# Two adaptively normalised gated layers, convolution then spatial mixing, with split-precision matmuls

A Trainium2 kernel in raw Bass, and a series of changes to it. Each change is traced through the code, then its result is given.

The sync engine streams weight blocks of 128 by 1024 values into the four slots of `raw`; each block raises `landed` for its slot, and a slot is refilled once `consumed` shows that its old block has been used. For each weight block the scalar engine writes the F32R high part into `w_hi`, the vector engine writes the remainder `raw` minus `w_hi` into `w_lo`, and the tensor engine forms the products high by high, high by low and low by high. A trip of the layer-A loop handles twelve blocks, eight of weights and four of modulation columns; the vector engine folds the latter into `acc` straight from `raw`. The counting semaphores `hi_cut`, `consumed` and `blocks` order these engines, and `blocks` tells the scalar engine when a slot of `w_hi` and `w_lo` is free again. Normalisation statistics, the convolution, the gates and the residual update run on the scalar, vector and Pool engines between the matmuls; the tensor engine sums the squares over the partitions.

## The inputs

The reference program's inputs, by name, type and shape:

~~~text
x: float32 [1, 512, 1024]
c: float32 [1, 1024]
norm_g: float32 [2, 1024]
w_mod: float32 [2, 1024, 3072]
b_mod: float32 [2, 3072]
a_w_in: float32 [1, 1024, 8192]
a_w_conv: float32 [1, 2048, 3]
a_w_out: float32 [1, 2048, 1024]
b_w_in: float32 [1, 1024, 6144]
b_ln_g: float32 [1, 2048]
b_ln_b: float32 [1, 2048]
b_w_s: float32 [1, 8, 128, 128]
b_b_s: float32 [1, 8, 128]
b_w_out: float32 [1, 2048, 1024]
final_g: float32 [1024]
~~~

## The kernel

This version passes the check below. Parts that the changes do not touch are left out, as marked.

~~~python
from contextlib import ExitStack
import numpy as np
import concourse.bass as bass
from concourse import mybir
F32 = mybir.dt.float32
F32R = mybir.dt.float32r
ACT = mybir.ActivationFunctionType
ALU = mybir.AluOpType
P = 128
D = 1024
S = 512
E = 2048
KD = D // P
KE = E // P
NCH = S // P
HALF = S // 2
EPS = 1e-6
SLOT = 1024
RING = 4
N_RSQRT = 6
X_STEPS = KD + 2 + 1
SQUARES = KD + 2
SQ_STEPS = 1 + 6 + 2
SQ_START = 5
DIRECT = (3, 5)
FREE = 2
WARM = (15, 3, 12)
WARM_END = 8
LEAD = 3
PAIRS = KE // 2
DPAIRS = KD // 2
W_AOUT = 8 * PAIRS
W_BV = W_AOUT + 4 * DPAIRS
W_BUZ = W_BV + 16
W_BOUT = W_BUZ + 4 * PAIRS
W_END = W_BOUT + 4 * DPAIRS
Q_END = 4 * DPAIRS + 4 * PAIRS + W_END
Q_MINUS_W = Q_END - W_END
START_ORDER = (["s0"] * 4 + [0] + ["s1"] * 4 + [2, 1] + ["s2"] * 4 + [3] + ["s3"] * 4
               + [5, 4, "m0", 6, "m1", 7, "m2", "m3", 8, 9, 10])
S_AT = [[q for q, what in enumerate(START_ORDER) if what == f"s{kp}"] for kp in range(4)]
CUT_ORDER = [what for what in START_ORDER if not isinstance(what, str)]
Q_START = len(START_ORDER)
A_ORDER = ["m0", 0, 1, "m1", 2, 3, "m2", 4, "m3", 5, 6, 7]
A_MOD_AT = [A_ORDER.index(f"m{k}") for k in range(4)]
A_W_AT = [A_ORDER.index(k) for k in range(8)]
A_Q0 = Q_START - len(A_ORDER)
C_NORM = 0
C_BMOD = C_NORM + 2 * KD
C_C = C_BMOD + 6 * KD
C_LNG = C_C + KD
C_LNB = C_LNG + KE
C_FG = C_LNB + KE
C_CONV = C_FG + KD
N_COL = C_CONV + 3 * KE
def build(nc, stream, xt, cols_d, wst_d, bs_d, out):
    ctx = ExitStack()
    with ctx:
        def sb(name, shape, dt=F32):
            return ctx.enter_context(nc.sbuf_tensor(name, shape, dt))
        def sem(name):
            return ctx.enter_context(nc.semaphore(name))
        raw = sb("raw", [P, RING, SLOT])
        w_hi = sb("w_hi", [P, RING, SLOT], F32R)
        w_lo = sb("w_lo", [P, RING, SLOT], F32R)
        x = sb("x", [P, KD, S])
        h_hi = sb("h_hi", [P, KD, S], F32R)
# ... lines 68 to 77 left out
        ssum = sb("ssum", [P, S])
        term = sb("term", [P, 2, P])
        acc = sb("acc", [P, 2, S])
        cols = sb("cols", [P, N_COL])
# ... lines 82 to 93 left out
        pp = [ctx.enter_context(nc.psum_tensor(f"pp{b}", [P, S], F32)) for b in range(4)]
        p_aux = ctx.enter_context(nc.psum_tensor("p_aux", [P, 4, S], F32))
        p_small, p_rstd = p_aux[:, 0, :], p_aux[:, 1, :]
        p_pair = [p_aux[:, 2 + u, :] for u in range(2)]
        landed = [sem(f"landed{j}") for j in range(RING)]
        consumed = sem("consumed")
        hi_cut = sem("hi_cut")
        blocks = sem("blocks")
        cols_in, x_in, ws_in, bs_in = sem("cols_in"), [sem(f"x_in{k}") for k in range(4)], sem("ws_in"), sem("bs_in")
        consts = sem("consts")
        sc_ready = sem("sc_ready")
        acc_used = sem("acc_used")
        ws_hi_cut, ws_cut = sem("ws_hi_cut"), sem("ws_cut")
        rs_summed = sem("rs_summed")
        sq_ready = sem("sq_ready")
        sq_odd = sem("sq_odd")
        direct_done = sem("direct_done")
        sq_added = sem("sq_added")
        stat_sum, var_ready, power_ready = sem("stat_sum"), sem("var_ready"), sem("power_ready")
        half_done = sem("half_done")
        diag_ready, rstd_bc = sem("diag_ready"), sem("rstd_bc")
        rstd_copied = sem("rstd_copied")
        amp_ready = sem("amp_ready")
        h_scaled = sem("h_scaled")
        h_made, h_hi_cut, h_cut = sem("h_made"), sem("h_hi_cut"), sem("h_cut")
        cg_ready, xh_used, sz_ready, bg_used = sem("cg_ready"), sem("xh_used"), sem("sz_ready"), sem("bg_used")
        y_cut = sem("y_cut")
        x_updated = sem("x_updated")
        v_gelu, v_cut = sem("v_gelu"), sem("v_cut")
        u_gelu = sem("u_gelu")
        vn_cut, sv_done, sv_used = sem("vn_cut"), sem("sv_done"), sem("sv_used")
        z_silu = sem("z_silu")
        out_ready, out_sent = sem("out_ready"), sem("out_sent")
        dve_step = sem("dve_step")
        def q_round(q):
            return 16 * (q // RING + 1)
        ALL = slice(0, S)
        halves = [slice(0, HALF), slice(HALF, S)]
        def x_squared(k):
            return tmp[:, k, :] if k < 4 else (rs_bc, bs_bc)[k // 2 - 2][:, S * (k % 2):S * (k % 2 + 1)]
        def last_bank(layer, half):
            return 2 * ((layer + 1 + half) % 2)
        def v_bank(st):
            return pp[(st + 2) % 4]
        p_half = [p_rstd, p_pair[0]]
        free_at_start = {"act": [sz_ready, u_gelu, z_silu], "pe": [sv_done, blocks],
                         "dve": [bg_used, y_cut, x_updated, v_cut]}
        block = ctx.enter_context(nc.Block())
        @block.sync
        def _(sp):
            sp.dma_start(cols[:, :], cols_d[:, :]).then_inc(cols_in, 16)
            for k in range(4):
                sp.dma_start(x[:, 2 * k:2 * k + 2, :], xt[:, 2 * k:2 * k + 2, :]).then_inc(x_in[k], 16)
            for q in range(RING):
                sp.dma_start(raw[:, q, :], stream[q, :, :]).then_inc(landed[q], 16)
            with sp.Fori(1, Q_END // RING) as r:
                for j in range(RING):
                    sp.wait_ge(consumed, RING * r + (j - RING + 1))
                    sp.dma_start(raw[:, j, :], stream[RING * r + j, :, :]).then_inc(landed[j], 16)
            for n in range(KD):
                half, k = n // DPAIRS, 2 * (n % DPAIRS)
                sp.wait_ge(out_ready, 2 * n + 2)
                at = slice(HALF * half, HALF * (half + 1))
                sp.dma_start(out[:, k:k + 2, at], x[:, k:k + 2, at]).then_inc(out_sent, 16)
            sp.wait_ge(out_sent, 16 * KD)
        @block.gpsimd
        def _(pool):
            pool.memset(ident[:, :], 0.0).then_inc(consts, 1)
            pool.memset(ones[:, :], 1.0).then_inc(consts, 1)
            pool.wait_ge(consts, 2)
            pool.affine_select(out=ident[:, :], in_=ident[:, :], compare_op=ALU.not_equal, fill=1.0, base=0,
                               pattern=[[-1, P]], channel_multiplier=1).then_inc(consts, 1)
            pool.memset(minus_half[:, :], -0.5).then_inc(consts, 1)
            pool.wait_ge(consts, 4)
            for n, k in enumerate((3, 5)):
                pool.wait_ge(sq_ready, k + 1)
                if n:
                    pool.wait_ge(sq_odd, n)
                pool.tensor_tensor(work[:, 0, :], work[:, 0, :] if n else x_squared(1), x_squared(k),
                                   ALU.add).then_inc(sq_odd, 1)
            for k in range(N_RSQRT):
                pool.wait_ge(var_ready, k + 1)
                pool.tensor_tensor(rstd[:, :], variance[:, :], minus_half[:, :], ALU.pow).then_inc(power_ready, 1)
                if k == 0:
                    pool.wait_ge(rstd_copied, 1)
                    for kp in range(1, DPAIRS + 2):
                        if kp > 1:
                            kt = 2 * kp - 3
                            pool.wait_ge(h_hi_cut, kt + 1)
                            pool.wait_ge(h_cut, kt)
                            pool.tensor_tensor(h_lo[:, kt, :], tmp[:, kt % 4, :], h_hi[:, kt, :].bitcast(F32),
                                               ALU.subtract).then_inc(h_cut, 1)
                        for kt in (2 * kp, 2 * kp + 1):
                            if kt < KD:
                                if kt >= 4:
                                    pool.wait_ge(h_cut, kt - 3)
                                pool.tensor_tensor(tmp[:, kt % 4, :], x[:, kt, :], work[:, 1, :],
                                                   ALU.mult).then_inc(h_scaled, 1)
                if k in (0, 2):
                    pool.wait_ge(stat_sum, k + 1)
                    pool.memset(ssum[:, :], 0.0).then_inc(sq_added, 1)
        @block.scalar
        def _(act):
            for s in free_at_start["act"]:
                act.sem_inc(s, FREE)
            def cut_hi(w, slot, land, first=False):
                act.wait_ge(landed[slot[1]], land)
                if not first:
                    act.wait_ge(blocks, 2 * w - (2 * LEAD - FREE))
                act.activation(w_hi[:, slot[0], :], raw[:, slot[1], :], ACT.Copy).then_inc(hi_cut, 1)
            def cut_hi_start(w):
                q = START_ORDER.index(w)
                cut_hi(w, (w % 4, q % 4), q_round(q), first=w < LEAD)
            def cut_hi_late(n, s):
                w = s + LEAD
                cut_hi(4 * n + w, (w % 4, w % 4), 16 * (n + Q_MINUS_W // 4 + w // 4 + 1))
            def h_tiles(layer, done, tiles, at):
                for k in tiles:
                    act.wait_ge(h_scaled, done + k + 1)
                    act.activation(tmp[:, k % 4, at], tmp[:, k % 4, at], ACT.Identity,
                                   scale=amp[:, KD * layer + k:KD * layer + k + 1],
                                   bias=mod[:, 3 * KD * layer + k:3 * KD * layer + k + 1]).then_inc(h_made, 1)
                    act.wait_ge(h_made, done + k + 1)
                    act.activation(h_hi[:, k, at], tmp[:, k % 4, at], ACT.Copy).then_inc(h_hi_cut, 1)
            act.wait_ge(cols_in, 16)
            act.activation(silu_c[:, :], cols[:, C_C:C_C + KD], ACT.Silu).then_inc(sc_ready, 1)
            for k in range(KD):
                act.wait_ge(x_in[k // 2], 16)
                act.activation(x_squared(k), x[:, k, :], ACT.Square).then_inc(sq_ready, 1)
            for kp, before, after in ((0, [0], [2]), (1, [1], []), (2, [3], [5]), (3, [4], [6])):
                if kp == 0:
                    act.wait_ge(consts, 3)
                    act.wait_ge(power_ready, 1)
                    act.wait_ge(sq_added, SQ_START)
                    for st in range(2):
                        ins = act.activation(work[:, 0, P * st:P * (st + 1)], ident[:, :], ACT.Copy,
                                             scale=rstd[:, st:st + 1])
                    ins.then_inc(diag_ready, 1)
                    cut_hi_start(0)
                    act.wait_ge(h_scaled, 2)
                    act.activation(work[:, 1, :], p_rstd[:, :], ACT.Copy).then_inc(rstd_copied, 1)
                if kp:
                    for w in before:
                        cut_hi_start(w)
                act.wait_ge(amp_ready, kp + 1)
                h_tiles(0, 0, (2 * kp, 2 * kp + 1), ALL)
                for w in after:
                    cut_hi_start(w)
            act.dma_start(rs_bc[:, :], wst_d[:, :]).then_inc(ws_in, 16)
            act.dma_start(bs_bc[:, :], bs_d[:, :]).then_inc(bs_in, 16)
            for u in range(2):
                act.wait_ge(blocks, FREE + 9)
                act.wait_ge(h_cut, KD)
                act.activation(tmp[:, 2 + u, :], pp[u][:, :], ACT.Copy).then_inc(cg_ready, 1)
            cut_hi_start(7)
            cut_hi_start(8)
            for u in range(2):
                act.wait_ge(blocks, FREE + 10 + u + 1)
                act.activation(tmp[:, u, :], p_pair[u][:, :], ACT.Silu).then_inc(sz_ready, 1)
            cut_hi_start(9)
            cut_hi_start(10)
            with act.Fori(1, PAIRS) as i:
                for s in range(8):
                    q = A_Q0 + A_W_AT[s]
                    cut_hi(8 * i + (s + LEAD), ((s + LEAD) % 4, q % 4), 48 * i + q_round(q))
                    if s == 2:
                        act.wait_ge(y_cut, 2 * i + FREE)
                        for u in range(2):
                            act.wait_ge(blocks, 16 * i + (FREE + 2 + u + 1))
                            act.activation(tmp[:, 2 + u, :], pp[u][:, :], ACT.Copy).then_inc(cg_ready, 1)
                    if s == 6:
                        for u in range(2):
                            act.wait_ge(blocks, 16 * i + (FREE + 10 + u + 1))
                            act.activation(tmp[:, u, :], pp[u][:, :], ACT.Silu).then_inc(sz_ready, 1)
            def square_x(layer, j):
                for u in range(2):
                    act.wait_ge(x_updated, 2 * j + (X_STEPS * layer + FREE + u + 2))
                    act.wait_ge(sq_added, 2 * j + (SQ_START + SQ_STEPS * layer + 1))
                    act.activation(tmp[:, 2 + u, :], x[:, bass.ds(2 * j + u, 1), :], ACT.Square).then_inc(sq_ready, 1)
            def square_half(layer, half):
                for u in range(2):
                    act.wait_ge(x_updated, X_STEPS * layer + FREE + 1 + 6 + 2 * half + u + 1)
                    if half == 1:
                        act.wait_ge(stat_sum, 2 * layer + 2)
                    act.activation(work[:, 1, HALF * u:HALF * (u + 1)], x[:, 6 + u, halves[half]],
                                   ACT.Square).then_inc(sq_ready, 1)
            act.wait_ge(ws_in, 16)
            act.activation(ws[:, :, 0, :], rs_bc[:, :].rearrange("q (h p) -> q h p", p=P),
                           ACT.Copy).then_inc(ws_hi_cut, 1)
            act.wait_ge(consts, 3)
            act.activation(ones_r[:, :], ones[:, :], ACT.Copy).then_inc(ws_hi_cut, 1)
            with act.Fori(0, DPAIRS - 1) as j:
                for s in range(4):
                    cut_hi_late(j + W_AOUT // 4, s)
                square_x(0, j)
            act.wait_ge(rs_summed, 1)
            for n in range(2):
                act.activation(rs_bc[:, n * S:(n + 1) * S], p_pair[n][:, :], ACT.Copy).then_inc(sv_used, 1)
            last = W_AOUT // 4 + DPAIRS - 1
            cut_hi_late(last, 0)
# ... lines 294 to 306 left out
            def v_gelus(c, sts, wait):
                for st in sts:
                    act.wait_ge(*wait(st))
                    act.activation(tmp[:, st, :], v_bank(st)[:, :], ACT.Gelu).then_inc(v_gelu, 1)
# ... lines 311 to 314 left out
            v_gelus(0, (2, 3), lambda st: (blocks, FREE + 2 * W_BV + 6 + st - 1))
            with act.Fori(1, 4) as c:
                for s in range(4):
                    cut_hi_late(c + W_BV // 4, s)
                act.wait_ge(v_cut, 4 * c + FREE)
                v_gelus(c, range(NCH), lambda st: (blocks, 8 * c + (FREE + 2 * W_BV + 6 + st // 2 + 1)))
            with act.Fori(0, PAIRS) as i:
                for s in range(4):
                    cut_hi_late(i + W_BUZ // 4, s)
# ... lines 324 to 329 left out
                for u in range(2):
                    act.wait_ge(blocks, 8 * i + (FREE + 2 * W_BUZ + 6 + u + 1))
                    act.activation(tmp[:, u, :], pp[u][:, :], ACT.Silu).then_inc(z_silu, 1)
            with act.Fori(0, DPAIRS - 1) as j:
                for s in range(4):
                    cut_hi_late(j + W_BOUT // 4, s)
# ... lines 336 to 340 left out
        def _(pe):
            for s in free_at_start["pe"]:
                pe.sem_inc(s, FREE)
            def unit(out, stationary, rhs_hi, rhs_lo, kts, first, last):
                for n, kt in enumerate(kts):
                    hi, lo = stationary(n)
                    pe.matmul(out, hi, rhs_hi(kt), start=first and n == 0, stop=False)
                    pe.matmul(out, hi, rhs_lo(kt), start=False, stop=False)
                    mm = pe.matmul(out, lo, rhs_hi(kt), start=False, stop=last and n == len(kts) - 1)
                return mm
            def weights(ring, u, width=256):
                return lambda n: tuple(a[:, ring, width * n + P * u:width * n + P * (u + 1)] for a in (w_hi, w_lo))
            def rows(a, at=ALL):
                return lambda kt: a[:, kt, at]
            def keep_clock(n):
                for _ in range(n):
                    pe.matmul(pp[3][:, 0:P], ones[:, :], ones[:, :], start=True, stop=True)
            def mod_columns(pairs, used, begun=False):
                pe.wait_ge(consumed, used)
                for col, parts in pairs:
                    for n, part in enumerate(parts):
                        mm = pe.matmul(p_small[:, col:col + 1], part, ones[:, 0:1], start=n == 0 and not begun,
                                       stop=n == len(parts) - 1, skip_group_check=begun)
                mm.then_inc(acc_used, 1)
            def group_columns(n, used):
                mod_columns([(2 * n + t, [acc[:, n, P * t:P * (t + 1)]]) for t in range(2)], used)
            def half_sums(layer, half):
                pe.wait_ge(sq_added, SQ_START + SQ_STEPS * layer + 1 + 6 + half + 1)
                for st in range(2):
                    pe.matmul(p_half[half][:, st:st + 1], ssum[:, HALF * half + P * st:HALF * half + P * (st + 1)],
                              ones[:, 0:1], start=st == 0, stop=False, skip_group_check=True)
                pe.wait_ge(sq_ready, KD + SQUARES * layer + 6 + 2 * half + 2)
                for st in range(2):
                    mm = pe.matmul(p_half[half][:, st:st + 1], work[:, 1, HALF + P * st:HALF + P * (st + 1)],
                                   ones[:, 0:1], start=False, stop=True, skip_group_check=True)
                mm.then_inc(stat_sum, 1)
            def broadcast(out, n, at):
                pe.wait_ge(diag_ready, n)
                pe.matmul(out, ones[:, :], work[:, 0, at], start=True, stop=True).then_inc(rstd_bc, 1)
            def start_columns(kp):
                mod_columns([(4 * kp + t, [acc[:, kp % 2, P * t:P * (t + 1)]]) for t in range(4)], S_AT[kp][3] + 1,
                            begun=kp == 0)
            def direct_columns():
                for n, kt in enumerate(DIRECT):
                    q = S_AT[0][kt // 2]
                    pe.wait_ge(landed[q % 4], q_round(q))
                    for t in range(4):
                        at = S * (kt % 2) + P * t
                        mm = pe.matmul(p_small[:, t:t + 1], raw[:, q % 4, at:at + P], silu_c[:, kt:kt + 1],
                                       start=n == 0 and t == 0, stop=False, skip_group_check=True)
                    mm.then_inc(direct_done, 1)
# ... lines 392 to 404 left out
            for kp in range(4):
                w = (0, 1, 3, 4)[kp]
                pe.wait_ge(consumed, START_ORDER.index(w) + 1)
                def part(b, u, n, stationary, moving, start, stop):
                    at = slice(S * n + P * (2 * b + u), S * n + P * (2 * b + u + 1))
                    return pe.matmul(pp[2 * b + u][:, :], stationary[:, w % 4, at], moving[:, 2 * kp + n, :],
                                     start=start, stop=stop)
                for n in range(2):
                    k = 2 * kp + n
                    if k == 0:
                        pe.wait_ge(h_hi_cut, 1)
                        for s in (w_hi, w_lo):
                            for b in range(2):
                                for u in range(2):
                                    part(b, u, n, s, h_hi, s is w_hi, False)
                    pe.wait_ge(h_cut, k + 1)
                    for b in range(2):
                        for u in range(2):
                            if k:
                                part(b, u, n, w_hi, h_hi, False, False)
                                part(b, u, n, w_lo, h_hi, False, False)
                            mm = part(b, u, n, w_hi, h_lo, False, k == KD - 1)
                        if n == 1:
# ... lines 428 to 430 left out
                w = (2, 5)[kp // 2]
                pe.wait_ge(consumed, START_ORDER.index(w) + 1)
                for u in range(2):
                    for n in range(2):
# ... lines 435 to 441 left out
            for w in (6, 7):
                pe.wait_ge(consumed, START_ORDER.index(w) + 1)
                for u in range(2):
                    unit(pp[2 + u][:, :], weights(w % 4, u), rows(h_hi), rows(h_lo), range(4 * (w - 6), 4 * (w - 5)),
# ... lines 446 to 449 left out
            with pe.Fori(1, PAIRS) as i:
                for s in range(8):
                    q = A_Q0 - 12 + A_W_AT[s + 8 - LEAD] if s < LEAD else A_Q0 + A_W_AT[s - LEAD]
                    pe.wait_ge(consumed, 12 * i + (q + 1))
                    if s == 0:
                        pe.wait_ge(sz_ready, 2 * i + FREE)
# ... lines 456 to 467 left out
            def out_slot(layer, w0, j, s):
                pe.wait_ge(consumed, 4 * j + (w0 + s + Q_MINUS_W + 1))
                pe.wait_ge(y_cut, KE * layer + 4 * (s + 1) + FREE)
            def out_product(layer, w0, j):
                for s in range(4):
                    out_slot(layer, w0, j, s)
                    for u in range(2):
                        if s == 0:
                            pe.wait_ge(x_updated, 2 * j + (X_STEPS * layer + FREE + u))
                        unit(pp[2 * layer + u][:, :], weights(s, u), rows(y_hi), rows(y_lo),
                             range(4 * s, 4 * s + 4), s == 0, s == 3).then_inc(blocks, 1)
# ... lines 479 to 507 left out
            def v_tile(st, s, n):
                kt = 2 * s + n
                left_hi, left_lo = (a[:, kt, P * st:P * (st + 1)] for a in (h_hi, h_lo))
                right_hi, right_lo = (a[:, s, S * n:S * (n + 1)] for a in (w_hi, w_lo))
                pe.matmul(v_bank(st)[:, :], left_hi, right_hi, start=kt == 0, stop=False)
                pe.matmul(v_bank(st)[:, :], left_hi, right_lo, start=False, stop=False)
                return pe.matmul(v_bank(st)[:, :], left_lo, right_hi, start=False, stop=kt == KD - 1)
            for half in range(2):
# ... lines 516 to 519 left out
                for s in range(4):
                    pe.wait_ge(consumed, W_BV + s + Q_MINUS_W + 1)
                    for n in range(2):
                        pe.wait_ge(h_cut, KD * (1 + half) + 2 * s + n + 1)
# ... lines 524 to 534 left out
            with pe.Fori(1, 4) as c:
                for s in range(4):
                    pe.wait_ge(consumed, 4 * c + (W_BV + s + Q_MINUS_W + 1))
                    for st in range(NCH):
                        if s == 0:
# ... lines 540 to 545 left out
            with pe.Fori(0, PAIRS) as i:
                for s in range(4):
                    pe.wait_ge(consumed, 4 * i + (W_BUZ + s + Q_MINUS_W + 1))
                    if s == 0:
                        pe.wait_ge(u_gelu, 2 * i + FREE)
# ... lines 551 to 580 left out
        def _(dve):
# ... lines 582 to 585 left out
            def step(ins):
                ins.then_inc(dve_step, 1)
                at[0] = at[0] + 1
                return at[0]
            def after(n):
                dve.wait_ge(dve_step, n)
            def loop(start, end, steps, body):
                base = at[0]
                with dve.Fori(start, end) as i:
                    at[0] = i * steps + (base - start * steps)
                    body(i)
                at[0] = base + (end - start) * steps
            def f32(ap):
                return ap.bitcast(F32)
            def cut_lo(n, slot):
                dve.wait_ge(hi_cut, n)
                dve.tensor_tensor(w_lo[:, slot[0], :], raw[:, slot[1], :], f32(w_hi[:, slot[0], :]),
                                  ALU.subtract).then_inc(consumed, 1)
            def cut_lo_start(w):
                cut_lo(CUT_ORDER.index(w) + 1, (w % 4, START_ORDER.index(w) % 4))
            def cut_lo_late(n, s):
                w = s + LEAD
                cut_lo(4 * n + (w + 1), (w % 4, w % 4))
            start_at = [None, 0]
            def start_tile(kp, kt):
                q, n = S_AT[kp][kt // 2], kt % 2
                a, w = acc[:, kp % 2, :], raw[:, q % 4, S * n:S * (n + 1)]
                if n == 0:
                    dve.wait_ge(landed[q % 4], q_round(q))
                if kt:
                    dve.wait_ge(*start_at)
                    ins = dve.scalar_tensor_tensor(out=a, in0=w, scalar=silu_c[:, kt:kt + 1], in1=a,
                                                   op0=ALU.mult, op1=ALU.add)
                else:
                    ins = dve.tensor_scalar(a, w, silu_c[:, kt:kt + 1], None, ALU.mult)
                if n == 0:
                    start_at[:] = dve_step, step(ins)
                else:
                    ins.then_inc(consumed, 1)
                    start_at[:] = consumed, q + 1
            def release(n):
                dve.wait_ge(direct_done, n + 1)
                dve.sem_inc(consumed, 1)
            def start_tiles(kp, *kts):
                for kt in kts:
                    start_tile(kp, kt)
            def mod_slot(rq, land, half, buf, used, wait_acc=None):
# ... lines 633 to 635 left out
                if half:
                    dve.wait_ge(consumed, used)
                for n in range(4):
                    kt = 4 * half + n
                    w = raw[:, rq, 256 * n:256 * (n + 1)]
                    a = acc[:, buf, 0:256]
                    if kt == 0:
                        ins = dve.tensor_scalar(a, w, silu_c[:, kt:kt + 1], None, ALU.mult)
                    else:
                        if n:
                            after(at[0])
                        ins = dve.scalar_tensor_tensor(out=a, in0=w, scalar=silu_c[:, kt:kt + 1], in1=a,
                                                       op0=ALU.mult, op1=ALU.add)
                    if n < 3:
                        step(ins)
                    else:
                        ins.then_inc(consumed, 1)
            def add_squares(layer, ready, n, src, where):
                dve.wait_ge(sq_ready, ready + (KD + SQUARES * layer))
                dve.wait_ge(sq_added, n + (SQ_START + SQ_STEPS * layer))
                dve.tensor_tensor(ssum[:, where], ssum[:, where], src, ALU.add).then_inc(sq_added, 1)
            def rsqrt(k, src, scale, n):
                dve.tensor_scalar(variance[:, 0:n], src, scale, EPS, ALU.mult, ALU.add).then_inc(var_ready, 1)
            def diagonals(k, n, first):
                dve.wait_ge(power_ready, k)
                for st in range(n):
                    ins = dve.tensor_scalar(work[:, 0, P * (first + st):P * (first + st + 1)], ident[:, :],
                                            rstd[:, st:st + 1], None, ALU.mult)
                    if st < n - 1:
                        step(ins)
                ins.then_inc(diag_ready, 1)
            def scale_pair(kp, scale, where):
                for k in (2 * kp, 2 * kp + 1):
                    dve.tensor_tensor(tmp[:, k % 4, where], x[:, k, where], scale, ALU.mult).then_inc(h_scaled, 1)
            def cut_h_pair(done, kp, where):
                for k in (2 * kp, 2 * kp + 1):
                    cut_h_tile(done, k, where)
            def cut_h_tile(done, k, where):
                dve.wait_ge(h_hi_cut, done + k + 1)
                dve.tensor_tensor(h_lo[:, k, where], tmp[:, k % 4, where], f32(h_hi[:, k, where]),
                                  ALU.subtract).then_inc(h_cut, 1)
            for n, k in enumerate((2, 4, 6, 7)):
# ... lines 678 to 680 left out
                dve.tensor_tensor(ssum[:, :], ssum[:, :] if n else x_squared(0), x_squared(k),
                                  ALU.add).then_inc(sq_added, 1)
            dve.wait_ge(sc_ready, 1)
            start_tiles(0, 0)
            dve.wait_ge(sq_odd, 2)
            dve.wait_ge(sq_added, 4)
            dve.tensor_tensor(ssum[:, :], ssum[:, :], work[:, 0, :], ALU.add).then_inc(sq_added, 1)
            start_tiles(0, 1)
            dve.wait_ge(stat_sum, 1)
# ... lines 690 to 702 left out
            for kp in range(4):
# ... lines 704 to 707 left out
                n = step(dve.scalar_tensor_tensor(out=amp[:, k:k + 2], in0=p_small[:, 4 * kp:4 * kp + 2], scalar=1.0,
                                                  in1=cols[:, C_BMOD + KD + k:C_BMOD + KD + k + 2],
                                                  op0=ALU.add, op1=ALU.add))
                m = step(dve.tensor_tensor(mod[:, k:k + 2], p_small[:, 4 * kp + 2:4 * kp + 4],
                                           cols[:, C_BMOD + k:C_BMOD + k + 2], ALU.add))
                after(m)
                dve.tensor_tensor(amp[:, k:k + 2], amp[:, k:k + 2], cols[:, C_NORM + k:C_NORM + k + 2],
# ... lines 715 to 720 left out
                if kp < 3:
                    start_tiles(kp + 1, *((2, 3) if kp in (0, 2) else (1, 2, 3)))
                if kp < 3:
                    start_tiles(kp + 1, 4, 5, 6, 7)
                if kp % 2 == 0:
                    cut_lo_start((2, 5)[kp // 2])
            def group_slot(i, k):
                if isinstance(i, int):
                    q = START_ORDER.index(f"m{k}")
                    mod_slot(q % 4, q_round(q), k % 2, k // 2, q, 4 if k % 2 == 0 else None)
                else:
                    q = A_Q0 + A_MOD_AT[k]
                    mod_slot(q % 4, 48 * i + q_round(q), k % 2, k // 2, 12 * i + q,
                             2 * i + (3 + k // 2) if k % 2 == 0 else None)
            def convolve(i, u, n, t):
                w = cols[:, bass.ds(2 * i + (C_CONV + KE * t + u), 1)]
                if t == 1:
                    dve.wait_ge(xh_used, 2 * i + (u + 1))
                    return step(dve.tensor_scalar(work[:, u, :], tmp[:, 2 + u, :], w, None, ALU.mult))
                after(n)
                to, fro = ((1, S), (0, S - 1)) if t == 0 else ((0, S - 1), (1, S))
                return step(dve.scalar_tensor_tensor(out=work[:, u, to[0]:to[1]], in0=tmp[:, 2 + u, fro[0]:fro[1]],
                                                     scalar=w, in1=work[:, u, to[0]:to[1]],
                                                     op0=ALU.mult, op1=ALU.add))
            def layer_a(i):
                first = isinstance(i, int)
                def cut(s):
                    if first:
                        cut_lo_start(s + LEAD)
                    else:
                        q = A_Q0 + A_W_AT[s]
                        cut_lo(8 * i + (s + LEAD + 1), ((s + LEAD) % 4, q % 4))
                if not first:
                    group_slot(i, 0)
                    cut(0)
                    cut(1)
                    group_slot(i, 1)
                    cut(2)
                    cut(3)
                    group_slot(i, 2)
                else:
                    group_slot(i, 0)
                    cut(3)
                    group_slot(i, 1)
                for u in range(2):
                    dve.wait_ge(cg_ready, 2 * i + (u + 1))
                    dve.wait_ge(blocks, 16 * i + (FREE + (10 if first else 6 + u + 1)))
                    dve.tensor_tensor(tmp[:, 2 + u, :], tmp[:, 2 + u, :], pp[2 + u][:, :],
                                      ALU.mult).then_inc(xh_used, 1)
                cut(4)
                n = [convolve(i, u, None, 1) for u in range(2)]
                n = [convolve(i, u, n[u], 0) for u in range(2)]
                n = [convolve(i, u, n[u], 2) for u in range(2)]
                if first:
                    group_slot(i, 2)
                group_slot(i, 3)
                cut(5)
                cut(6)
                for u in range(2):
                    after(n[u])
                    dve.wait_ge(sz_ready, 2 * i + (FREE + u + 1))
                    n[u] = step(dve.tensor_tensor(work[:, u, :], work[:, u, :], tmp[:, u, :], ALU.mult))
# ... lines 783 to 789 left out
                step(dve.tensor_tensor(mod[:, bass.ds(4 * i + 16, 4)], p_small[:, 0:4],
                                       cols[:, bass.ds(4 * i + (C_BMOD + 16), 4)], ALU.add))
            def cut_y(i, made, base):
                n = []
                for u in range(2):
                    dve.wait_ge(made, base + (u + 1))
                    n.append(step(dve.tensor_scalar(y_hi[:, bass.ds(2 * i + u, 1), :], work[:, u, :], 1.0, None,
                                                    ALU.mult)))
                for u in range(2):
                    after(n[u])
                    dve.tensor_tensor(y_lo[:, bass.ds(2 * i + u, 1), :], work[:, u, :],
                                      f32(y_hi[:, bass.ds(2 * i + u, 1), :]), ALU.subtract).then_inc(y_cut, 1)
            layer_a(0)
            loop(1, PAIRS, 4 * 3 + 3 * 2 + 2 + 2 + 1, layer_a)
            def gate(layer, k):
                c = 3 * KD * layer + 2 * KD
                return mod[:, bass.ds(k + c, 1)] if not isinstance(k, int) else mod[:, c + k:c + k + 1]
            def update_x(layer, j):
                for u in range(2):
                    w = (W_AOUT, W_BOUT)[layer]
                    dve.wait_ge(blocks, 8 * j + (FREE + 2 * w + 6 + u + 1))
                    xa = x[:, bass.ds(2 * j + u, 1), :]
                    dve.scalar_tensor_tensor(out=xa, in0=pp[2 * layer + u][:, :], scalar=gate(layer, 2 * j + u), in1=xa,
                                             op0=ALU.mult, op1=ALU.add).then_inc(x_updated, 1)
                for u in range(2):
                    add_squares(layer, 2 * j + (u + 1), 2 * j + (u + 1), tmp[:, 2 + u, :], ALL)
            def update_half(layer, half):
                w = (W_AOUT, W_BOUT)[layer]
                for u in range(2):
# ... lines 819 to 823 left out
                    dve.scalar_tensor_tensor(out=xa, in0=pp[last_bank(layer, half) + u][:, 0:HALF],
                                             scalar=gate(layer, 6 + u), in1=xa,
                                             op0=ALU.mult, op1=ALU.add).then_inc(x_updated, 1)
                    if u == 0 and layer == 1:
                        add_half(layer, half)
            def add_half(layer, half):
                add_squares(layer, 6 + 2 * half + 1, 6 + half + 1, work[:, 1, 0:HALF], halves[half])
            def start_rstd(k, half):
                dve.wait_ge(stat_sum, k if k < 4 else k - 1)
                rsqrt(k, p_half[half][:, 0:2], 1.0 / D, 2)
# ... lines 834 to 837 left out
            dve.scalar_tensor_tensor(
                out=amp[:, KD:2 * KD], in0=mod[:, 4 * KD:5 * KD], scalar=1.0,
                in1=cols[:, C_NORM + KD:C_NORM + 2 * KD], op0=ALU.add, op1=ALU.mult)
            with dve.Fori(0, DPAIRS - 1) as j:
                for s in range(4):
                    cut_lo_late(j + W_AOUT // 4, s)
# ... lines 844 to 880 left out
            def v_parts(c, sts):
                n = {}
                for st in sts:
                    dve.wait_ge(v_gelu, 4 * c + (st + 1))
                    step(dve.bn_stats(bstat[:, st, bass.ds(c, 1), :], tmp[:, st, :]))
                    n[st] = step(dve.tensor_scalar(y_hi[:, bass.ds(4 * c, 4), P * st:P * (st + 1)],
                                                   tmp[:, st, :].rearrange("p (m e) -> p m e", e=P), 1.0, None,
                                                   ALU.mult))
                    if st > sts[0]:
                        v_low(c, st - 1, n)
                v_low(c, sts[-1], n)
            def v_low(c, st, n):
                after(n[st])
                dve.tensor_tensor(y_lo[:, bass.ds(4 * c, 4), P * st:P * (st + 1)],
                                  tmp[:, st, :].rearrange("p (m e) -> p m e", e=P),
                                  f32(y_hi[:, bass.ds(4 * c, 4), P * st:P * (st + 1)]),
                                  ALU.subtract).then_inc(v_cut, 1)
            def layer_b_v(c):
                for s in range(4):
                    cut_lo_late(c + W_BV // 4, s)
                v_parts(c, range(NCH))
# ... lines 902 to 914 left out
            def layer_b_uz(i):
# ... lines 916 to 954 left out
                for u in range(2):
                    after(n[u])
                    dve.scalar_tensor_tensor(out=out[u], in0=mixed[u][:, :, 1, :], scalar=gain[u], in1=out[u],
                                             op0=ALU.mult, op1=ALU.add).then_inc(sv_used, 1)
                n = []
                for u in range(2):
# ... lines 961 to 986 left out
def _slot(w, row, col, n_tiles, width):
    part = w[row:row + n_tiles * P, col:col + width].reshape(n_tiles, P, width)
    return part.transpose(1, 0, 2).reshape(P, n_tiles * width)
def _stream(w_mod, a_in, a_out, b_in, b_out):
    def mod_group(g, half):
        return _slot(w_mod[g // 12], 512 * half, 256 * (g % 12), 4, 256)
# ... lines 993 to 1008 left out
    def start_slot(kp, j):
        parts = [_slot(w_mod[0], 256 * j, col + 256 * kp, 2, 256).reshape(P, 2, 256) for col in (D, 0)]
        return np.concatenate(parts, axis=2).reshape(P, SLOT)
    def from_order(order, i, base):
        for n, what in enumerate(order):
            if not isinstance(what, str):
                yield w[base + what]
            elif what[0] == "s":
                yield start_slot(int(what[1]), order[:n].count(what))
            else:
                k = int(what[1])
                yield mod_group(8 + 2 * i + k // 2, k % 2)
# ... lines 1021 to 1025 left out
def kernel(x, c, norm_g, w_mod, b_mod, a_w_in, a_w_conv, a_w_out, b_w_in, b_ln_g, b_ln_b, b_w_s, b_b_s, b_w_out,
# ... lines 1027 to 1041 left out
    args = [nc.dram_tensor(f"in_{n}", v.shape, F32, kind="ExternalInput").ap() for n, v in arrays.items()]
    out = nc.dram_tensor("out_t", (P, KD, S), F32, kind="ExternalOutput").ap()
# ... lines 1044 to 1047 left out
~~~

## The check

Each version is built for the chip and then run in the instruction-level simulator with its race detector on. The run must end, and the outputs must be finite and agree with the reference within bounds. A version can fail by a data race (a PSUM bank conflict among them), a semaphore race, a deadlock, NaN or inf, wrong values, a read of memory that it has not written, or a refusal by the build. The simulator fills memory that was never written with NaN and refuses most reads of bytes that still belong to an earlier tile.

## Change 1, to the kernel above

~~~diff
--- before.py
+++ after.py
@@ -125,6 +125,8 @@
         z_silu = sem("z_silu")
         out_ready, out_sent = sem("out_ready"), sem("out_sent")
         dve_step = sem("dve_step")
+        neg_cut = sem("neg_cut")
+        lo_in = [sem(f"lo_in{j}") for j in range(RING)]
         def q_round(q):
             return 16 * (q // RING + 1)
         ALL = slice(0, S)
@@ -192,6 +194,12 @@
                 if k in (0, 2):
                     pool.wait_ge(stat_sum, k + 1)
                     pool.memset(ssum[:, :], 0.0).then_inc(sq_added, 1)
+                if k == 0:
+                    with pool.Fori(1, PAIRS) as i:
+                        for s in range(8):
+                            pool.wait_ge(neg_cut, 8 * i + (s + 1 - 8))
+                            pool.dma_start(w_lo[:, (s + LEAD) % 4, :], stream[12 * i + (A_Q0 + A_W_AT[s]), :, :],
+                                           accum_op=ALU.add).then_inc(lo_in[(s + LEAD) % 4], 16)
         @block.scalar
         def _(act):
             for s in free_at_start["act"]:
@@ -256,6 +264,7 @@
                 for s in range(8):
                     q = A_Q0 + A_W_AT[s]
                     cut_hi(8 * i + (s + LEAD), ((s + LEAD) % 4, q % 4), 48 * i + q_round(q))
+                    act.activation(w_lo[:, (s + LEAD) % 4, :], raw[:, q % 4, :], ACT.Copy, scale=-1.0).then_inc(neg_cut, 1)
                     if s == 2:
                         act.wait_ge(y_cut, 2 * i + FREE)
                         for u in range(2):
@@ -748,8 +757,8 @@
                     if first:
                         cut_lo_start(s + LEAD)
                     else:
-                        q = A_Q0 + A_W_AT[s]
-                        cut_lo(8 * i + (s + LEAD + 1), ((s + LEAD) % 4, q % 4))
+                        dve.wait_ge(lo_in[(s + LEAD) % 4], 32 * i + (16 * (s // 4 + 1) - 32))
+                        dve.engine_nop().then_inc(consumed, 1)
                 if not first:
                     group_slot(i, 0)
                     cut(0)
~~~

In the layer-A loop, the scalar engine writes negated `raw` into `w_lo`, a gpsimd DMA accumulates `stream` onto it, and `dve.engine_nop()` replaces `cut_lo`. Two things are to be checked: whether the accumulate from `stream` into the F32R `w_lo` builds and leaves `raw` minus `w_hi`, and whether each nop's `consumed` increment lands after the `lo_in` wait and all earlier increments of `consumed`.

`pool.dma_start` takes F32 `stream` as source and F32R `w_lo` as destination. The Trainium skill's page "DMA: Bandwidth & Descriptors" allows accumulating and casting on DMAs issued from GpSimd, and counts every float32r destination as a cast, so the form builds. `scale=-1.0` is exact and the F32R output rounds `raw` as it does for `w_hi`, so `w_lo` first holds minus `w_hi`. Each DMA waits for its own count of `neg_cut`, 1 to 56. At `i` = 1, `s` = 0 the source is stream 12 + 19 + 1 = 32, the block in `raw` slot 0, so `w_lo` slot 3 ends as the difference. The `blocks` wait in `cut_hi` had freed that slot.

`lo_in[3]` gains 16 per DMA, and trip 1 waits for 16, then 32. The nop follows that wait. The skill's page "VectorE: DVE Perf Modes" says an ENGINE_NOP reaches the engine, so in the FIFO queue it stands behind `group_slot(1, 0)`, which makes `consumed` 32. The nop makes it 33, the count that this weight's matmuls and the refill of `raw` slot 0 wait for. In its loop Pool waits only for `neg_cut`, which the scalar engine raises right after the `hi_cut` copy that `cut_lo` used to wait for, so no circle arises.

Verdict: it passes the check.

Result: the version passed the check.

## Change 2, on top of change 1

~~~diff
--- before.py
+++ after.py
@@ -125,7 +125,7 @@
         z_silu = sem("z_silu")
         out_ready, out_sent = sem("out_ready"), sem("out_sent")
         dve_step = sem("dve_step")
-        neg_cut = sem("neg_cut")
+        neg_cut, lo_begun = sem("neg_cut"), sem("lo_begun")
         lo_in = [sem(f"lo_in{j}") for j in range(RING)]
         def q_round(q):
             return 16 * (q // RING + 1)
@@ -758,7 +758,7 @@
                         cut_lo_start(s + LEAD)
                     else:
                         dve.wait_ge(lo_in[(s + LEAD) % 4], 32 * i + (16 * (s // 4 + 1) - 32))
-                        dve.engine_nop().then_inc(consumed, 1)
+                        dve.sem_inc(consumed, 1)
                 if not first:
                     group_slot(i, 0)
                     cut(0)
~~~

The increment of `consumed` in the looped `cut` moves from `dve.engine_nop()` to `dve.sem_inc`, and an unused semaphore `lo_begun` is declared. Two things are to be checked: whether `consumed` reaches each count only after the earlier vector instructions that increment it have finished, and whether the wait on `lo_in` orders the accumulated `w_lo` before the matmuls that read it.

`group_slot(1, 0)` hands `mod_slot` stream 12 + 19 = 31 in `raw` slot 3, with `used` equal to 31. Its fourth operation reads `raw[:, rq, 256 * n:256 * (n + 1)]` and on completion raises `consumed` to 32. Next comes `cut(0)`: a wait for `lo_in[3]` at 16, then `dve.sem_inc(consumed, 1)`. The Trainium skill's page "PSUM — Partial Sum Buffer" says semaphore operations run on the sequencer, which waits only until prior instructions are dispatched, not until they complete. The `lo_in` count comes from a scalar copy of stream 32 and a Pool DMA, and neither uses slot 3 of `raw`. So `sem_inc` can turn 31 into 32 while the fourth operation still reads. The sync engine's wait at `r` = 8, `j` = 3 is for 32, and stream 35 then overwrites slot 3. That is a semaphore race on `consumed`.

The wait on `lo_in` precedes `sem_inc` on one sequencer, and the matmuls' count of 33 cannot be reached from 31 without this increment, so the second place holds. `lo_begun` changes nothing. On the chip, modulation sums can take in the wrong block.

Verdict: it fails with a semaphore race.

Result: the version failed with a semaphore race.

~~~text
SemaphoreRace: DVE (I-2884) increments semaphore 104:consumed from 32 to 33 and is not ordered after SP (I-3784)'s wait for it >= 32, which can be met by DVE (I-2878) (incremented it to 32) and also by this update: on hardware the wait may pass after either.
~~~

## Change 3, on top of change 1

This one passes the check and is taken as given; some later changes start from it.

~~~diff
--- before.py
+++ after.py
@@ -125,7 +125,7 @@
         z_silu = sem("z_silu")
         out_ready, out_sent = sem("out_ready"), sem("out_sent")
         dve_step = sem("dve_step")
-        neg_cut = sem("neg_cut")
+        neg_cut, lo_begun = sem("neg_cut"), sem("lo_begun")
         lo_in = [sem(f"lo_in{j}") for j in range(RING)]
         def q_round(q):
             return 16 * (q // RING + 1)
@@ -198,7 +198,8 @@
                     with pool.Fori(1, PAIRS) as i:
                         for s in range(8):
                             pool.wait_ge(neg_cut, 8 * i + (s + 1 - 8))
-                            pool.dma_start(w_lo[:, (s + LEAD) % 4, :], stream[12 * i + (A_Q0 + A_W_AT[s]), :, :],
+                            pool.sem_inc(lo_begun, 1)
+                            pool.dma_start(w_lo[:, (s + LEAD) % 4, :].bitcast(F32), raw[:, (A_Q0 + A_W_AT[s]) % 4, :],
                                            accum_op=ALU.add).then_inc(lo_in[(s + LEAD) % 4], 16)
         @block.scalar
         def _(act):
@@ -758,7 +759,7 @@
                         cut_lo_start(s + LEAD)
                     else:
                         dve.wait_ge(lo_in[(s + LEAD) % 4], 32 * i + (16 * (s // 4 + 1) - 32))
-                        dve.engine_nop().then_inc(consumed, 1)
+                        dve.memset(term[:, 0, 2 * s:2 * s + 2], 0.0).then_inc(consumed, 1)
                 if not first:
                     group_slot(i, 0)
                     cut(0)
~~~

## Change 4, to the kernel above

This one passes the check and is taken as given; a later change starts from it.

~~~diff
--- before.py
+++ after.py
@@ -125,6 +125,8 @@
         z_silu = sem("z_silu")
         out_ready, out_sent = sem("out_ready"), sem("out_sent")
         dve_step = sem("dve_step")
+        neg_cut, lo_begun = sem("neg_cut"), sem("lo_begun")
+        lo_in = [sem(f"lo_in{j}") for j in range(RING)]
         def q_round(q):
             return 16 * (q // RING + 1)
         ALL = slice(0, S)
~~~

## Change 5, on top of change 4

~~~diff
--- before.py
+++ after.py
@@ -258,6 +258,7 @@
                 for s in range(8):
                     q = A_Q0 + A_W_AT[s]
                     cut_hi(8 * i + (s + LEAD), ((s + LEAD) % 4, q % 4), 48 * i + q_round(q))
+                    act.activation(w_lo[:, (s + LEAD) % 4, :], raw[:, q % 4, :], ACT.Copy, scale=-1.0).then_inc(neg_cut, 1)
                     if s == 2:
                         act.wait_ge(y_cut, 2 * i + FREE)
                         for u in range(2):
~~~

After each `cut_hi` in the layer-A loop, the scalar engine also writes negated `raw` into `w_lo` and increments `neg_cut`, while `cut_lo` stays as it was. Two things are to be checked: whether that write of `w_lo` is ordered before the `cut_lo` write to the same slot, and whether its read of `raw` ends before `consumed` lets the sync engine refill that slot.

At `i` = 1, `s` = 0, `cut_hi(8 * i + (s + LEAD), ...)` handles weight 11. Its activation writes `w_hi` slot 3 and raises `hi_cut` to 12. The added activation comes after it and writes minus `raw` slot 0 into `w_lo` slot 3, raising only `neg_cut`. On the vector engine `cut(0)` calls `cut_lo(12, (3, 0))`, whose only wait is `dve.wait_ge(hi_cut, n)` for 12. That count is met when the first activation ends, while the second can be running or not yet begun. The subtract also writes `w_lo` slot 3, so two engines write the same 1024 columns in no fixed order: a data race. If the scalar write lands last, the matmuls multiply by minus the weight's high part in place of the small remainder.

For `raw`, the subtract raises `consumed` to 33, and the sync engine at `r` = 9, `j` = 0 waits for 33 before it loads stream 36 into slot 0. `neg_cut` is not part of that chain, so the scalar engine can still be reading slot 0. This second fault needs the subtract to have finished, so the clash over `w_lo` is met first.

Verdict: it fails with a data race.

Result: the version failed with a data race.

~~~text
RaceCondition: Single-core race (core 0)
WRITE(w_lo) without proper synchronization with prior op WRITE(w_lo) which is Activation instruction #47, but this WRITE is only synchronized with Activation instructions through #46.
Prior Instruction I-305 : ACT Activation out=[dt.float32r@w_lo_set+3072:[[4096, 128], [1, 1024]]] in=[dt.float32@raw_set:[[4096, 128], [1, 1024]], 0, -1, 0] func=ActivationFunctionType.Copy  update:S[neg_cut]++1
Current Instruction I-2795 : DVE TensorTensor wait:S[hi_cut]>=R[DVE_tmp_2792] out=[dt.float32r@w_lo_set+3072:[[4096, 128], [1, 1024]]] in=[dt.float32@raw_set:[[4096, 128], [1, 1024]], dt.float32@w_hi_set+3072:[[4096, 128], [1, 1024]]] op=AluOpType.subtract  update:S[consumed]++1
~~~

## Change 6, on top of change 1

~~~diff
--- before.py
+++ after.py
@@ -198,7 +198,7 @@
                     with pool.Fori(1, PAIRS) as i:
                         for s in range(8):
                             pool.wait_ge(neg_cut, 8 * i + (s + 1 - 8))
-                            pool.dma_start(w_lo[:, (s + LEAD) % 4, :], stream[12 * i + (A_Q0 + A_W_AT[s]), :, :],
+                            pool.dma_start(w_lo[:, (s + LEAD) % 4, :].bitcast(F32), raw[:, (A_Q0 + A_W_AT[s]) % 4, :],
                                            accum_op=ALU.add).then_inc(lo_in[(s + LEAD) % 4], 16)
         @block.scalar
         def _(act):
@@ -758,7 +758,7 @@
                         cut_lo_start(s + LEAD)
                     else:
                         dve.wait_ge(lo_in[(s + LEAD) % 4], 32 * i + (16 * (s // 4 + 1) - 32))
-                        dve.engine_nop().then_inc(consumed, 1)
+                        dve.sem_inc(consumed, 1)
                 if not first:
                     group_slot(i, 0)
                     cut(0)
~~~

The accumulating DMA now takes its source from `raw` and views `w_lo` as F32, and `dve.sem_inc` replaces `dve.engine_nop()` in the looped `cut`. Two things are to be checked: whether each count of `consumed` implies that all earlier vector instructions incrementing it have finished, and whether the DMA has read its `raw` slot before the sync engine refills it.

Trip 1 of `layer_a` runs `group_slot(i, 0)` and then `cut(0)`. The first uses stream 31 in `raw` slot 3, and the last of its four vector operations carries `.then_inc(consumed, 1)`, the step from 31 to 32. `cut(0)` waits for `lo_in[3]` at 16 and then executes `dve.sem_inc(consumed, 1)`, which the vector engine's sequencer performs without passing through the engine's queue. Nothing between them waits for that last operation: `lo_in[3]` reports the DMA of weight 11, fed from stream 32. The `sem_inc` can therefore supply the 32nd count. The sync engine's `sp.wait_ge(consumed, RING * r + (j - RING + 1))` at `r` = 8, `j` = 3 asks for 32 and then refills slot 3, which the operation may still be reading. The count does not say which instruction finished, so this is a semaphore race on `consumed`.

The DMA's own source is `raw` slot 0. Its refill waits for 33, which cannot be reached from 31 without the `sem_inc` that follows the full 16 of `lo_in[3]`. That read is safe; the read of slot 3 is not.

Verdict: it fails with a semaphore race.

Result: the version failed with a semaphore race.

~~~text
SemaphoreRace: DVE (I-2834) increments semaphore 104:consumed from 32 to 33 and is not ordered after SP (I-3734)'s wait for it >= 32, which can be met by DVE (I-2828) (incremented it to 32) and also by this update: on hardware the wait may pass after either.
~~~

## Change 7, on top of change 3

~~~diff
--- before.py
+++ after.py
@@ -759,7 +759,7 @@
                         cut_lo_start(s + LEAD)
                     else:
                         dve.wait_ge(lo_in[(s + LEAD) % 4], 32 * i + (16 * (s // 4 + 1) - 32))
-                        dve.memset(term[:, 0, 2 * s:2 * s + 2], 0.0).then_inc(consumed, 1)
+                        dve.memset(term[:, 0, 0:2], 0.0).then_inc(consumed, 1)
                 if not first:
                     group_slot(i, 0)
                     cut(0)
~~~

The memset that increments `consumed` in the looped `cut` now writes `term[:, 0, 0:2]` for every `s`, instead of a separate pair of columns for each. Two things are to be checked: whether successive memsets of those same two columns are ordered against each other, and whether each `consumed` increment comes after the `lo_in` wait for its own `w_lo` slot.

`cut(0)` and `cut(1)` stand next to each other in `layer_a`. Each waits on `lo_in` and then sets `term[:, 0, 0:2]`, the same two columns. In trip 1 the only wait between the two memsets is for `lo_in[0]` at 16. That count comes from Pool's DMA for `s` = 1. The scalar step behind it waits for stream 33 in `raw` slot 1, loaded once `consumed` is 30, and for `blocks` at 20, the end of weight 8, whose matmuls wait for `consumed` at 29. The first memset raises `consumed` to 33, so none of these counts implies that it has ended, and no `dve_step` wait lies between. Two vector writes of the same bytes have no wait ordering them: a data race. Both write 0.0, so a chip would hold the same bytes in either order; it is the detector's rule that is broken.

Each memset comes after the wait for its own slot, `lo_in[3]` for `s` = 0 and `lo_in[0]` for `s` = 1, and carries its increment through the vector queue. The second place holds, and the first decides.

Verdict: it fails with a data race.

Result: the version failed with a data race.

~~~text
RaceCondition: Single-core race (core 0)
WRITE(term) without proper synchronization with prior op WRITE(term) which is DVE instruction #105, but this WRITE is only synchronized with DVE instructions through #103.
Prior Instruction I-2842 : DVE Memset wait:S[lo_in3]>=R[DVE_tmp_2839] out=[dt.float32@term_set:[[256, 128], [1, 2]]] mode=Const constant=0  update:S[consumed]++1
Current Instruction I-2844 : DVE Memset wait:S[lo_in0]>=R[DVE_tmp_2839] out=[dt.float32@term_set:[[256, 128], [1, 2]]] mode=Const constant=0  update:S[consumed]++1
~~~

## Change 8, on top of change 3

~~~diff
--- before.py
+++ after.py
@@ -759,7 +759,7 @@
                         cut_lo_start(s + LEAD)
                     else:
                         dve.wait_ge(lo_in[(s + LEAD) % 4], 32 * i + (16 * (s // 4 + 1) - 32))
-                        dve.memset(term[:, 0, 2 * s:2 * s + 2], 0.0).then_inc(consumed, 1)
+                        dve.sem_inc(consumed, 1)
                 if not first:
                     group_slot(i, 0)
                     cut(0)
~~~

In the looped `cut`, the memset of `term` that incremented `consumed` is replaced by `dve.sem_inc(consumed, 1)`. Two things are to be checked: whether `consumed` cannot reach a waited count while an earlier vector instruction that increments it is still running, and whether the wait on `lo_in` before the increment orders the DMA's accesses to `w_lo` and `raw` before later users of those slots.

The memset went through the vector queue, behind the modulation operations that also raise `consumed`. `dve.sem_inc(consumed, 1)` is a sequencer operation and needs only that those have been dispatched. In trip 1 `cut(0)` follows `group_slot(1, 0)`, whose fourth operation reads columns 768 to 1023 of `raw` slot 3 and is to bring `consumed` from 31 to 32. The wait for `lo_in[3]` at 16 concerns weight 11, copied from slot 0, so it passes whether or not that operation has ended. If `sem_inc` comes first, it makes 32 itself. At `r` = 8, `j` = 3 the sync engine waits for exactly 32 and loads stream 35 over slot 3 during the read. Two updates can meet one wait, a semaphore race on `consumed`; `group_slot(i, 1)` before `cut(2)` repeats the pattern.

The DMA reads `raw` slot 0 and updates `w_lo` slot 3. Both are finished at the full 16, which the sequencer awaits before its increment; the refill of slot 0 and the matmuls ask for 33, out of reach without it. The second place holds, but slot 3 of `raw` stays exposed, on the chip too.

Verdict: it fails with a semaphore race.

Result: the version failed with a semaphore race.

~~~text
SemaphoreRace: DVE (I-2842) increments semaphore 104:consumed from 32 to 33 and is not ordered after SP (I-3742)'s wait for it >= 32, which can be met by DVE (I-2836) (incremented it to 32) and also by this update: on hardware the wait may pass after either.
~~~
